# A change to a kernel

A Trainium2 kernel in Tile. Each change is traced through the code before it is run; then its result is given, and at the end why.

## The inputs

From the reference program:

~~~python
D_MODEL = 1024
BATCH = 1
SEQ = 512
DEPTH = 2
GRID_W = 64
CTX_LEN = 256
HEAD_DIM = 64
N_HEADS = D_MODEL // HEAD_DIM
HEADS_A = N_HEADS // 2
HEADS_B = N_HEADS - HEADS_A
GQA_GROUP = 4
KV_A = HEADS_A // GQA_GROUP
KV_B = HEADS_B // GQA_GROUP
WINDOW = 128
Q_BLOCK = 128
HEADS_C = D_MODEL // (2 * HEAD_DIM)
FFN_HIDDEN = ((8 * D_MODEL // 3 + 255) // 256) * 256
ROPE_THETA = 10000.0
EPS = 1e-6
NEG_INF = -1e30
N_EVEN = (DEPTH + 1) // 2
N_ODD = DEPTH // 2
EVEN_IN = (HEADS_A + 2 * KV_A + HEADS_B + 2 * KV_B) * HEAD_DIM
EVEN_OUT = (HEADS_A + HEADS_B) * HEAD_DIM
ODD_IN = 3 * 2 * HEADS_C * HEAD_DIM
ODD_OUT = HEADS_C * 2 * HEAD_DIM
kernel_name = "hybrid_dit_window_axial_diff_prefix"
_drawn_inputs = setup_inputs
def setup_inputs(seed: int = 0) -> dict:
    key = jax.random.key(seed)
    ks = jax.random.split(key, 26)
    f32 = jnp.float32
    def nrm(k, shape, s):
        return jax.random.normal(k, shape, f32) * s
    def gain(k, shape):
        return 1.0 + 0.02 * jax.random.normal(k, shape, f32)
    D, F, d = D_MODEL, FFN_HIDDEN, HEAD_DIM
    return {
        "x": nrm(ks[0], (BATCH, SEQ, D), 1.0),
        "c": nrm(ks[1], (BATCH, D), 1.0),
        "ctx": nrm(ks[2], (BATCH, CTX_LEN, D), 1.0),
        "c_ctx": nrm(ks[3], (D,), 1.0),
        "mod_w": nrm(ks[4], (DEPTH, D, 6 * D), 0.5 * D ** -0.5),
        "mod_b": nrm(ks[5], (DEPTH, 6 * D), 0.02),
        "norm_mix_w": gain(ks[6], (DEPTH, D)),
        "norm_ffn_w": gain(ks[7], (DEPTH, D)),
        "ev_w_in": nrm(ks[8], (N_EVEN, D, EVEN_IN), D ** -0.5),
        "ev_w_out": nrm(ks[9], (N_EVEN, EVEN_OUT, D), EVEN_OUT ** -0.5),
        "ev_qn_a": gain(ks[10], (N_EVEN, d)),
        "ev_kn_a": gain(ks[11], (N_EVEN, d)),
        "ev_qn_b": gain(ks[12], (N_EVEN, d)),
        "ev_kn_b": gain(ks[13], (N_EVEN, d)),
        "ev_sink_a": nrm(ks[14], (N_EVEN, HEADS_A), 0.5),
        "od_w_in": nrm(ks[15], (N_ODD, D, ODD_IN), D ** -0.5),
        "od_w_out": nrm(ks[16], (N_ODD, ODD_OUT, D), ODD_OUT ** -0.5),
        "od_qn": gain(ks[17], (N_ODD, d)),
        "od_kn": gain(ks[18], (N_ODD, d)),
        "od_lq1": nrm(ks[19], (N_ODD, d), 0.1),
        "od_lk1": nrm(ks[20], (N_ODD, d), 0.1),
        "od_lq2": nrm(ks[21], (N_ODD, d), 0.1),
        "od_lk2": nrm(ks[22], (N_ODD, d), 0.1),
        "od_subln": gain(ks[23], (N_ODD, 2 * d)),
        "ffn_w_in": nrm(ks[24], (DEPTH, D, 2 * F), D ** -0.5),
        "ffn_w_out": nrm(ks[25], (DEPTH, F, D), F ** -0.5),
    }
def setup_inputs(seed=0):
    import zlib
    import numpy as np
    out = dict(_drawn_inputs(seed))
    spreads = {}
    factors = {'norm_mix_w': 8.0,
     'norm_ffn_w': 6.625,
     'ev_qn_a': 8.0,
     'ev_kn_a': 8.0,
     'ev_qn_b': 8.0,
     'ev_kn_b': 8.0,
     'ev_sink_a': 8.0,
     'od_qn': 8.0,
     'od_kn': 8.0,
     'od_lq1': 8.0,
     'od_lk1': 8.0,
     'od_lq2': 37.516,
     'od_lk2': 8.0,
     'od_subln': 197.35}
    for name, (base, spread) in spreads.items():
        noise = np.random.default_rng([zlib.crc32(name.encode()), seed]).standard_normal(out[name].shape)
        drawn = base * np.exp(spread * noise) if base else spread * noise
        out[name] = __import__('jax').numpy.asarray(drawn.astype(out[name].dtype))
    for name, factor in factors.items():
        out[name] = (out[name] * factor).astype(out[name].dtype)
    return out
~~~

## The kernel

This version passes the check below. Parts that the changes do not touch are left out, as marked.

~~~python
# ... lines 1 to 5 stand in the diff
from concourse import mybir
from concourse._compat import with_exitstack
F32 = mybir.dt.float32
F32R = mybir.dt.float32r
BF16 = mybir.dt.bfloat16
AF = mybir.ActivationFunctionType
ALU = mybir.AluOpType
AX = mybir.AxisListType
AP = bass.AP
P = 128
D = 1024
KT = D // P
SEQ = 512
CTX = 256
NT = (SEQ + CTX) // P
NTX = SEQ // P
TOK = SEQ + CTX
HD = 64
FFN = 2816
NF = FFN // P
EPS = 1e-6
NEG = -1e30
GRID_W = 64
THETA = 10000.0
CTX_FIRST = (4, 5, 0, 1, 2, 3)
WBUF = 5
PBUF = 4
MODS0 = (0, 2, 2, 0)
LAM_INIT = 0.8 - 0.6 * math.exp(-0.3)
C_ID, C_S2, C_ONE, C_S4 = 0, 128, 130, 258
C_N = C_S4 + 4
def swap_pairs(ap):
    dims = [list(d) for d in ap.ap]
    step, n = dims[-1]
    return AP(ap.tensor, ap.offset + step, dims[:-1] + [[2 * step, n // 2], [-step, 2]])
def bc(ap, pos, n):
    dims = [list(d) for d in ap.ap]
    return AP(ap.tensor, ap.offset, dims[:pos] + [[0, n]] + dims[pos:])
def dram_rows(ap, n=P):
    return AP(ap.tensor, ap.offset, [[0, n]] + [list(d) for d in ap.ap])
@with_exitstack
def backbone(es: ExitStack, tc: tile.TileContext, x, c, ctx, c_ctx, mod_w, mod_b, norm_mix_w, norm_ffn_w,
             ev_w_in, ev_w_out, ev_qn_a, ev_kn_a, ev_qn_b, ev_kn_b, ev_sink_a,
             od_w_in, od_w_out, od_qn, od_kn, od_lq1, od_lk1, od_lq2, od_lk2, od_subln,
             ffn_w_in, ffn_w_out, consts, masks, rope, out):
    nc = tc.nc
    PSUM = bass.MemoryType.PSUM
    cp = es.enter_context(tc.tile_pool(name="cp", bufs=1))
    keep = es.enter_context(tc.tile_pool(name="keep", bufs=1))
    small = es.enter_context(tc.tile_pool(name="small", bufs=6))
    dram = es.enter_context(tc.tile_pool(name="dram", bufs=1, space=bass.MemoryType.DRAM))
    p_1 = es.enter_context(tc.tile_pool(name="p_1", bufs=1, space=PSUM))
    p_sc = None
    turn = {"acc": 0, "tr": 0, "sum": 0}
    def phase_pool(name, side="left", **kw):
        return tc.tile_pool(name=name, bufs=1, side=side, reuse_waits="tile", **kw)
    class Pool:
        def __init__(self, name, side="left", **kw):
            self.cm = phase_pool(name, side, **kw)
            self.pool = self.cm.__enter__()
        def close(self):
            self.cm.__exit__(None, None, None)
    def raw_tile(shape, name):
        return keep.tile(shape, F32, name=name, tag="raw", bufs=2)
    def acc_tile(name, n=512, one=None):
        if one is None:
            one = turn["acc"] = 1 - turn["acc"]
        return p_1.tile([P, 512], F32, name=name, tag=f"acc{one}")[:, :n]
    def z_tile(name, shape):
        return acc_tile(name).rearrange("p (k c) -> p k c", c=P)
    def tr_tile(name, shape, dt=F32, one=None):
        if one is None:
            one = turn["tr"] = 1 - turn["tr"]
        return p_1.tile(shape, dt, name=name, tag=f"tr{one}")
    @contextmanager
    def behind(*names):
        with ExitStack() as st:
            for name in names:
                if name in turn:
                    st.enter_context(tc.issue_after(turn[name].ins))
            yield
# ... lines 87 to 129 left out
    def mod_steps(l, part, n, new_tile, pool, bank, wide=None, room=("modr", 1)):
# ... lines 131 to 135 left out
        for pc in range(pieces):
            w = new_tile([P, kp, width], "modw")
# ... lines 138 to 146 left out
        yield
# ... lines 148 to 153 left out
    def mod_chunk(*args, **kw):
        for _ in mod_steps(*args, **kw):
            pass
    def mod_stream(groups, pool, bank):
# ... lines 158 to 163 left out
        def load(g, c, pc):
# ... lines 165 to 168 left out
            raws.append((g, c, pc, w))
        def products(g, c, pc, w):
            streams = c[3]
            if not pc:
                accs[c] = [pool.tile([P, width], F32, name="ma", tag="ma", bufs=6) for _ in range(streams)]
# ... lines 174 to 191 left out
            if pc and c == g[-1]:
                full.append(g)
        def sums(g):
            every = [acc for c in g for acc in accs.pop(c)]
# ... lines 196 to 202 left out
            yield
# ... lines 204 to 211 left out
        while pieces or raws or full or rows:
            if rows:
                for _ in rows.pop():
                    pass
            if full:
                rows.append(sums(full.pop()))
                next(rows[0])
            if len(raws) == 2 or not pieces and raws:
                with behind("evac"):
                    products(*raws.pop(0))
            if pieces:
                load(*pieces.pop(0))
            yield
# ... lines 225 to 258 left out
    def norm_steps(t, xt, l, f, pool, tags=(("nh", 2), ("nhc", 2)), room=None, bank=tr_tile, to=None, pool_scale=False):
# ... lines 260 to 262 left out
        halves = hc if isinstance(hc, list) else [hc[:, 0:4], hc[:, 4:8]]
# ... lines 264 to 271 left out
        yield
# ... lines 273 to 287 left out
    def norm_hT(*args, **kw):
        with tc.high_priority(300):
            for _ in norm_steps(*args, **kw):
                pass
    def unit(pool, views, shape, bufs, name, sub=None, new_tile=raw_tile):
        raw = new_tile(shape, name + "r")
        for dst, src in views(raw):
            turn["load"] = nc.sync.dma_start(dst, src)
        p_hi, p_lo = pool if isinstance(pool, tuple) else (pool, pool)
        hi = p_hi.tile(shape, F32R, name=name + "h", tag="whi", bufs=bufs)
        lo = p_lo.tile(shape, F32R, name=name + "l", tag="wlo", bufs=bufs)
        with behind("pool_scale"):
            nc.scalar.copy(hi, raw)
            (sub or nc.vector).tensor_sub(lo, raw, f32(hi))
        return hi, lo
# ... lines 303 to 310 left out
        w = pool.tile([P, 2, HD], F32, name="rw", tag="rw")
# ... lines 312 to 324 left out
        nc.sync.dma_start(rp, rope)
        n = nq + nk
        w = pool.tile([P, 2, 2, HD], F32, name="rw", tag="rw")
        nc.sync.dma_start(w[:, 0, 0, :], dram_rows(wq))
        nc.sync.dma_start(w[:, 0, 1, :], dram_rows(wk))
        nc.vector.tensor_scalar(w[:, 0, 0, :], w[:, 0, 0, :], HD ** -0.5, None, ALU.mult)
        for j in range(2):
            nc.vector.tensor_copy(w[:, 1, j, :].rearrange("p (a b) -> p a b", b=2), swap_pairs(w[:, 0, j, :]))
        tb = pool.tile([P, NTX, 2, n, HD], F32, name="rt", tag="rt")
        wc = pool.tile([P, n, HD], F32, name="rc", tag="rc")
        for j, h0, m in ((0, 0, nq), (1, nq, nk)):
            nc.vector.tensor_copy(wc[:, h0:h0 + m], bc(w[:, 0, j, :], 1, m))
            for i in range(2):
                wj = bc(bc(w[:, i, j, :], 1, m), 1, NTX)
                nc.vector.tensor_tensor(tb[:, :, i, h0:h0 + m], bc(rp[:, :, i, :], 2, m), wj, ALU.mult)
        return wc, tb
    def rotate_all(raw, h0, n, t, wc, tb, pool):
        sq = pool.tile([P, n * HD], F32, name="sq", tag="qz", bufs=2)
        nc.scalar.activation(sq, raw, AF.Square)
        ss = small.tile([P, n], F32, name="qss", tag="qss")
        nc.vector.tensor_reduce(ss, sq.rearrange("p (h d) -> p h d", d=HD), AX.X, ALU.add)
        r = rsqrt(ss, n, 1.0 / HD, "q")
        y = pool.tile([P, n, HD], F32, name="qy", tag="qy", bufs=2)
        rh = raw.rearrange("p (h d) -> p h d", d=HD)
        if t >= NTX:
            nc.vector.tensor_tensor(y, rh, wc[:, h0:h0 + n], ALU.mult)
            return y, r
        z = pool.tile([P, n, HD], F32, name="qz", tag="qz", bufs=2)
        nc.vector.tensor_tensor(z.rearrange("p h (a b) -> p (h a) b", b=2),
                                swap_pairs(raw), tb[:, t, 1].rearrange("p h (a b) -> p (h a) b", b=2), ALU.mult)
        nc.vector.tensor_tensor(y, rh, tb[:, t, 0], ALU.mult)
        nc.vector.tensor_add(y, y, z)
        return y, r
    def rotate(raw, nq, nk, t, w, tb, pool):
        n = nq + nk
        sq = pool.tile([P, n * HD], F32, name="sq", tag="qz", bufs=2)
        nc.scalar.activation(sq, raw, AF.Square)
        ss = small.tile([P, n], F32, name="qss", tag="qss")
        nc.vector.tensor_reduce(ss, sq.rearrange("p (h d) -> p h d", d=HD), AX.X, ALU.add)
        r = rsqrt(ss, n, 1.0 / HD, "q")
        y = pool.tile([P, n, HD], F32, name="qy", tag="qy", bufs=2)
        rh = raw.rearrange("p (h d) -> p h d", d=HD)
        parts = [p for p in ((0, 0, nq), (1, nq, nk)) if p[2]]
        if t >= NTX:
            for j, h0, m in parts:
                nc.vector.tensor_tensor(y[:, h0:h0 + m], rh[:, h0:h0 + m], bc(w[:, j, :], 1, m), ALU.mult)
            return y, r
        z = pool.tile([P, n, HD], F32, name="qz", tag="qz", bufs=2)
        for j, h0, m in parts:
            sn = tb[:, j, t, 1, :].rearrange("p (a b) -> p a b", b=2)
            nc.vector.tensor_tensor(z[:, h0:h0 + m].rearrange("p h (a b) -> p h a b", b=2),
                                    swap_pairs(rh[:, h0:h0 + m]), bc(sn, 1, m), ALU.mult)
            nc.vector.tensor_tensor(y[:, h0:h0 + m], rh[:, h0:h0 + m], bc(tb[:, j, t, 0, :], 1, m), ALU.mult)
        nc.vector.tensor_add(y, y, z)
        return y, r
    def project(ps, t, ws, c0, c1, ks=range(KT)):
        hs = [tile_T(j, t) for j in range(2)]
        for k in ks:
            whi, wlo = ws[k // 2]
            a, b = whi[:, k % 2, c0:c1], wlo[:, k % 2, c0:c1]
            nc.tensor.matmul(ps, hs[0][:, k, :], a, start=k == 0, stop=False)
            nc.tensor.matmul(ps, hs[0][:, k, :], b, start=False, stop=False)
            nc.tensor.matmul(ps, hs[1][:, k, :], a, start=False, stop=k == KT - 1)
    def residual(xt, ps, g, n, pool=None, eng=nc.vector, rb=2):
        tmp = ps if pool is None else pool.tile([P, 512], F32, name="rtmp", tag="rtmp", bufs=rb)
        nc.vector.tensor_mul(tmp, ps, g[:, n * 512:(n + 1) * 512])
        eng.tensor_add(xt[:, n * 512:(n + 1) * 512], xt[:, n * 512:(n + 1) * 512], tmp)
    def split(pool, src, shape, tag, bufs):
        hi = pool.tile(shape, F32R, name=tag + "h", tag=tag + "h", bufs=bufs)
        lo = pool.tile(shape, F32R, name=tag + "l", tag=tag + "l", bufs=bufs)
        turn[tag] = nc.scalar.copy(hi, src), nc.vector.tensor_sub(lo, src, f32(hi))
        return hi, lo
# ... lines 397 to 413 stand in the diff
        qs = {}
        yield qs, kT, vv
        for t in CTX_FIRST:
            ps = acc_tile("inps", 384, one=0) if b or t in CTX_FIRST[-2:] else p_sc.pool.tile([P, 1024], F32, name="inps", tag="sc", bufs=2)[:, :384]
            project(ps, t, ws, 0, 384, range(4))
            yield
            project(ps, t, ws, 0, 384, range(4, KT))
            raw = wp.tile([P, 384], F32, name="qkv", tag="qkv", bufs=2)
            nc.scalar.copy(raw, ps)
            nc.gpsimd.tensor_copy(vv[:, t, :], raw[:, 320:384])
            y, r = rotate(raw[:, 0:320], 4, 1, t, wc, tb, wp)
            nc.gpsimd.tensor_tensor(y, y, bc(r, 2, HD), ALU.mult)
            qd = wp.tile([P, 4, 2, HD], F32R, name="qd", tag="qd", bufs=2)
            nc.scalar.copy(qd[:, :, 0, :], y[:, 0:4])
            nc.vector.tensor_sub(qd[:, :, 1, :], y[:, 0:4], f32(qd[:, :, 0, :]))
            kd = wp.tile([P, 2, 2, HD], F32R, name="kd", tag="kd", bufs=2)
            kb = bc(y[:, 4, :], 1, 2)
            nc.scalar.copy(kd[:, 0], kb)
            nc.gpsimd.tensor_sub(kd[:, 1], kb, f32(kd[:, 0]))
            def turn_q(t=t, qd=qd):
# ... lines 434 to 440 stand in the diff
                pk = tr_tile("kpt", [P, 2, P], F32R)
                for j in range(2):
                    nc.tensor.transpose(pk[:, j, :], kd[:, j].rearrange("p a d -> p (a d)"), identr)
                nc.scalar.copy(kT[:, :, t * P:(t + 1) * P], f32(pk))
            later += [turn_q, turn_k]
            yield
    def attend0(b, t, state, o_t, sink, negsink, mp):
        qs, kT, vv = state
        isA = b < 2
        if t >= NTX:
            xt0, nx = 0, 0
        elif isA:
            xt0 = max(t - 1, 0)
            nx = min(t + 2, NTX) - xt0
        else:
            xt0, nx = 0, NTX
        n = CTX + nx * P
        k0, k1 = xt0 * P, (xt0 + nx) * P
        vt = [4, 5] + list(range(xt0, xt0 + nx))
        masks = []
        if isA and nx and t > 0:
            masks.append((t - 1 - xt0, 0))
        if isA and nx and t < NTX - 1:
            masks.append((t + 1 - xt0, 1))
        P4 = mp.tile([P, 4, TOK], F32, name="Pt", tag="Pt", bufs=2)
        Pt = [P4[:, h, :] for h in range(4)]
        for hp in range(2):
            nm = small.tile([P, 2], F32, name="nm", tag="nm")
            sm = small.tile([P, 2], F32, name="sm", tag="sm")
            hs = 4 * b + 2 * hp
            for hh in range(2):
                sc = p_sc.pool.tile([P, 1024], F32, name="sc", tag="sc", bufs=2)
                q = qs[t][:, 2 * hp + hh, :]
                for s0, c0, c1, last in ((256, SEQ, TOK, True), (512, k0, k1, not masks))[:2 if nx else 1]:
                    for j in range(2):
                        nc.tensor.matmul(sc[:, s0:s0 + c1 - c0], q, kT[:, j, c0:c1], start=j == 0, stop=bool(j and last))
                for a, (kk, mk) in enumerate(masks):
                    nc.tensor.matmul(sc[:, 512 + kk * P:512 + (kk + 1) * P], identb, maskb[:, mk, :],
                                     start=False, stop=a == len(masks) - 1)
                p = Pt[2 * hp + hh]
                s = sc[:, 256:256 + n]
                c1 = slice(hh, hh + 1)
                if isA:
                    mx = small.tile([P, 1], F32, name="mx", tag="mx")
                    nc.vector.tensor_reduce(mx, s, AX.X, ALU.max)
                    nc.vector.scalar_tensor_tensor(nm[:, c1], mx, -1.0, negsink[:, hs + hh:hs + hh + 1],
                                                   ALU.mult, ALU.min)
                else:
                    nc.vector.tensor_reduce(nm[:, c1], s, AX.X, ALU.max, negate=True)
                turn["exp"] = nc.scalar.activation(p[:, :n], s, AF.Exp, bias=nm[:, c1], accum_out=sm[:, c1])
                if not hh:
                    yield
            if isA:
                es_ = small.tile([P, 2], F32, name="es", tag="es")
                nc.gpsimd.tensor_add(es_, nm, sink[:, hs:hs + 2])
                nc.scalar.activation(es_, es_, AF.Exp)
                nc.vector.tensor_add(sm, sm, es_)
            rc = small.tile([P, 2], F32, name="rc", tag="rc")
            nc.vector.reciprocal(rc, sm)
            for hh in range(2):
                p = Pt[2 * hp + hh]
                nc.gpsimd.tensor_scalar(p[:, :n], p[:, :n], rc[:, hh:hh + 1], 1.0, ALU.mult, ALU.mult)
            yield
        av = acc_tile("av", 256, one=1)
        nk = n // P
        for kc in range(nk):
            pt = tr_tile("ppt", [P, 4, P], one=kc % 2)
            cs = slice(kc * P, (kc + 1) * P)
            for h in range(4):
                nc.tensor.transpose(pt[:, h, :], Pt[h][:, cs], ident)
            if kc % 2:
                nc.vector.tensor_copy(P4[:, :, cs], pt)
            else:
                nc.scalar.copy(P4[:, :, cs], pt)
            if kc % 2 or kc == nk - 1:
                yield kc == nk - 1
# ... lines 517 to 538 left out
    def weight1(h, u, wh, sub):
        def views(raw):
            for j in range(3):
                yield raw[:, :, j * P:(j + 1) * P], od_w_in[
                    0, u * 256:(u + 1) * 256, j * D + h * P:j * D + (h + 1) * P].rearrange("(j p) n -> p j n", p=P)
        return unit(wh, views, [P, 2, 384], WBUF, "wi", sub)
    class Proj1:
        def __init__(self, h, ws, tabs, wp, st, qp):
            self.h, self.ws, self.wp, self.qp = h, ws, wp, qp
            self.wc, self.tb = tabs
            self.kT = st.tile([P, 2, TOK], F32R, name="kT", tag="kT")
            self.vv = st.tile([P, NT, P], F32, name="vv", tag="vv")
# ... lines 551 to 553 left out
        def sums(self, t, ps, ks):
            project(ps[:, :self.width(t)], t, self.ws, 384 - self.width(t), 384, ks)
        def finish(self, t, ps):
            n, wp, kT, qs = self.width(t), self.wp.pool, self.kT, self.qs
            m, h0 = (n - P) // HD, 0 if t < NTX else 2
            raw = wp.tile([P, 384], F32, name="qkv", tag="qkv", bufs=4)
            nc.scalar.copy(raw[:, :n], ps[:, :n])
            nc.gpsimd.tensor_copy(self.vv[:, t, :], raw[:, n - P:n])
            y, r = rotate_all(raw[:, :n - P], h0, m, t, self.wc, self.tb, wp)
            nc.gpsimd.tensor_tensor(y, y, bc(r, 2, HD), ALU.mult)
            nq = m - 2
            if nq:
                qd = wp.tile([P, 2, 2, 2, HD], F32R, name="qd", tag="qd", bufs=3)
# ... lines 567 to 569 left out
            kd = wp.tile([P, 2, 2, HD], F32R, name="kd", tag="kd", bufs=3)
            nc.scalar.copy(kd[:, :, 0, :], y[:, nq:nq + 2])
            nc.gpsimd.tensor_sub(kd[:, :, 1, :], y[:, nq:nq + 2], f32(kd[:, :, 0, :]))
            def transposes():
                if nq:
# ... lines 575 to 578 left out
                    qt = self.qp.tile([P, 2, 2, P], F32R, name="qt", tag="qt", bufs=5)
                    nc.scalar.copy(qt, f32(pt))
                    qs[t] = qt
# ... lines 582 to 586 left out
    def attend1(h, t, state, o_t, nlam, subln, mp):
# ... lines 588 to 591 left out
        for a in range(2):
# ... lines 593 to 600 left out
            turn["exp"] = nc.scalar.activation(e, s, AF.Exp, bias=mx[:, a:a + 1], accum_out=sm[:, a:a + 1])
            E.append(e)
# ... lines 603 to 607 left out
        yield
# ... lines 609 to 620 left out
        yield
        av = acc_tile("av", P, one=1)
        for kc, PT in enumerate(pts):
            nc.tensor.matmul(av, PT, vv[:, vt[kc], :], start=kc == 0, stop=kc == NT - 1)
# ... lines 625 to 631 left out
    def out_units(wp, w_out, subs=(nc.gpsimd,), rooms=(raw_tile,)):
        for k in range(KT):
            def views(raw, k=k):
                yield raw, w_out[0, k * P:(k + 1) * P, :]
            yield unit(wp, views, [P, D], 8, "wo", subs[k % len(subs)], rooms[k % len(rooms)])
    class OutProj:
        def __init__(self, l, ws, o_t, xs, pool):
            self.l, self.ws, self.o_t, self.xs, self.g = l, ws, o_t, xs, {}
# ... lines 640 to 656 left out
        def sums(self, t, bank=None, pool=None, add=nc.vector, ns=range(2)):
            ohi, olo = tile_T(0, t), tile_T(1, t)
            for n in ns:
                ps = acc_tile("ops", one=bank)
                for k in range(KT):
                    a, b = (z[:, n * 512:(n + 1) * 512] for z in self.ws[k])
# ... lines 663 to 666 left out
    PRODUCTS = {"P1": ("G1", "B11", 0), "P2": ("G2", "B21", 2), "P3": ("S4", "B22", 1), "P4": ("U2", "T4", 0),
# ... lines 668 to 678 left out
        for th, after in (("1", (last_norm, differences)), ("2", (None, last_difference))):
# ... lines 680 to 682 left out
    def raw_quarters():
        wide = []
        def first_raw(name):
            i = QUARTERS.index(name) % 2
            if not i:
                wide.append(raw_tile([P, 2, 4, P], "wr"))
            return wide[-1][:, i]
        return first_raw
    def gate_up_blocks(l, N, H, order, first_raw, next_raw, ring, ahead, early, tmp, deep, hid, singles, z, after, done=None):
        raw, sums, ops, psum, tmps = {}, {}, {}, {}, {}
# ... lines 693 to 697 left out
        need = list(dict.fromkeys((f, uses(f, p)) for f, p in steps))
        loaded = 0
        lows = set()
        def load(f):
            nonlocal loaded
            while loaded <= min(f, NF - 1):
# ... lines 704 to 710 left out
        def source(n):
# ... lines 712 to 720 left out
            else:
                w = tr_tile("ws", [P, 4, P])
# ... lines 723 to 749 left out
        def product(f, p):
# ... lines 751 to 755 left out
            else:
                _, b, i = PRODUCTS[p]
# ... lines 758 to 774 left out
            elif p == "P5":
                copied("s5")
            elif p == "P6":
                copied("s2")
            elif p in ("P2", "P3"):
# ... lines 780 to 783 left out
            elif p == "P7":
                tmps[f, "c2"] = bank(f, 0)[:, N:2 * N] if N <= 256 else small_tile()
                nc.vector.tensor_add(tmps[f, "c2"], ps, tmps[f, "s5"])
            elif p == "P4":
# ... lines 788 to 793 left out
            elif p[:2] == "G2":
                tmps[f, "sg"] = small_tile()
                nc.scalar.activation(tmps[f, "sg"], ps, AF.Silu)
            elif p[:2] == "U2":
# ... lines 798 to 802 left out
        while n < len(QUARTERS) + 2:
            with behind(*((after,) if n >= len(early) else ())):
                operand(n)
            n += 1
        for s in order:
# ... lines 808 to 811 left out
            for _ in range(2 if i > 2 else 0):
# ... lines 813 to 815 left out
                elif n == len(early) + ahead:
# ... lines 817 to 823 left out
        held = 2
        g = [gate_row(0, 5, i, pool) for i in range(2)]
        for p, tiles in enumerate(((4, 5, 0), (1, 2, 3))):
# ... lines 827 to 865 left out
    def way_out1(xs, hidr, pool, places_w, places_h):
# ... lines 867 to 869 left out
        held = 4
        ready = {}
        def ready_hid(f):
            def views(raw):
                yield raw, ffn_w_out[1, f * P:(f + 1) * P, :]
# ... lines 875 to 880 left out
            else:
                w = [z.rearrange("p (k c) -> p k c", k=4) for z in unit(pool, views, [P, D], 5, "wd")]
# ... lines 883 to 895 left out
            for i in range(len(places)):
                sums(f, i)
        for f in range(NF - held, NF):
            ready_hid(f)
        for i, (t, n) in enumerate(places):
            for f in range(NF - held, NF):
                sums(f, i)
            residual(xs[t], banks[i], g, n)
            nc.sync.dma_start(out[0, t * P:(t + 1) * P, n * 512:(n + 1) * 512], xs[t][:, n * 512:(n + 1) * 512])
    class Pairs:
        def __init__(self):
            self.new = self.last = None
        def push(self, gen):
            self.flush()
            self.new, self.last = gen, self.new
            next(gen)
            if self.last:
                next(self.last)
        def step(self):
            next(self.new)
            self.flush()
        def flush(self):
            for _ in self.last or ():
                pass
            self.last = None
        def end(self):
            self.flush()
            for _ in self.new:
                pass
    class Staggered:
        def __init__(self):
            self.last = ()
        def push(self, gen):
            next(gen)
            self.flush()
            self.last = gen
        def flush(self):
            for _ in self.last:
                pass
            self.last = ()
    def start_tile(shape, name):
        return start.pool.tile(shape, F32, name=name, tag="mw", bufs=6)
    def start_mod(n):
        for part in range(2):
            mod_chunk(0, part, n, raw_tile if n == 3 and part == 0 else start_tile, start.pool, f"acc{part}", p_sc)
    p_sc = Pool("p_sc0", space=PSUM)
    wp = Pool("mw0", "right")
    xs = {t: load_x(t) for t in CTX_FIRST[:2]}
    start_mod(0)
    start_mod(1)
    xs.update({t: load_x(t) for t in CTX_FIRST[2:]})
    xT = start.pool.tile([P, KT, TOK], F32, name="xT")
    for t in CTX_FIRST:
        h = start.pool.tile([P, D], F32, name="nh", tag="nh", bufs=2)
        ss = small.tile([P, 1], F32, name="nss", tag="nss")
        nc.scalar.activation(h, xs[t], AF.Square, accum_out=ss)
        nc.vector.tensor_scalar(h, xs[t], rsqrt(ss, 1, 1.0 / D, "n"), None, ALU.mult)
        for g in range(2):
            pt = tr_tile("npt", [P, 4, P])
            for k in range(4):
                nc.tensor.transpose(pt[:, k, :], h[:, (4 * g + k) * P:(4 * g + k + 1) * P], ident)
            nc.scalar.copy(xT[:, 4 * g:4 * g + 4, t * P:(t + 1) * P], pt)
    start_mod(2)
    start_mod(3)
    for k in range(KT):
        for i, (s0, s1) in ((1, (SEQ, TOK)), (0, (0, SEQ))):
            nc.vector.tensor_scalar(xT[:, k, s0:s1], xT[:, k, s0:s1], aff[0][:, 0, k, i:i + 1],
                                    modc[0][:, 0, k, i:i + 1], ALU.mult, ALU.add)
        for s0, s1, ks in ((SEQ, TOK, slice(k - 1, k + 1)), (0, SEQ, slice(k, k + 1))):
            if s0 == 0 or k % 2:
                hi, lo = (cols_T(j, s0, s1)[:, ks, :] for j in range(2))
# ... lines 967 to 973 stand in the diff
    at = Pool("mix0")
    sink = at.pool.tile([P, 8], F32, name="sink")
    nc.sync.dma_start(sink, dram_rows(ev_sink_a[0]))
    negsink = at.pool.tile([P, 8], F32, name="negsink")
# ... lines 978 to 990 stand in the diff
    def scores0(i):
        if i not in attend:
            b, t = steps[i]
            attend[i] = attend0(b, t, state, o_t, sink, negsink, at.pool)
        next(attend[i])
    turned_all = set()
    def transposes0(i):
        if i in attend and i not in turned_all:
            if next(attend[i]):
                turned_all.add(i)
# ... lines 1001 to 1011 stand in the diff
                mod_runs.append(mod_steps(*mods.pop(0), raw_tile, at.pool, "acc0"))
                next(mod_runs[-1])
    def mod_ends():
        while mod_runs:
            for _ in mod_runs.pop(0):
# ... lines 1017 to 1066 stand in the diff
                if b == 1 and j == NT - 1:
                    mod_ends()
                    for k in range(2):
                        gate_mem(0, 2, k)
                if j == NT - 1:
                    state = nxt
                continue
            if t == 0:
                transposes0(i - 1)
                scores0(i)
                scores0(i)
                transposes0(i - 1)
                mod_ends()
                mod_run(1)
                scores0(i)
                transposes0(i - 1)
                scores0(i)
                values0(i - 1)
                mod_ends()
                wp.close()
                even.close()
# ... lines 1088 to 1113 stand in the diff
            values0(i - 1)
            if t == NT - 1:
                open_ctx()
            oproj.operand(t - 1)
        i = len(steps) - 1
        transposes0(i)
        oproj.sums(3, 0, ns=range(1))
        transposes0(i)
        transposes0(i)
        values0(i)
        oproj.operand(NT - 1)
        odd.close()
        at.close()
        half = TOK // 2
        nh_tiles = half // P
        blk = Pool("blk0")
        rawh = Pool("rawh0")
        b2 = [[blk.pool.tile([P, 4, half], F32R, name=f"b{kh + 1}2{j}") for j in range(2)] for kh in range(2)]
        rh = [rawh.pool.tile([P, 4, half], F32, name=f"rawh{kh}") for kh in range(2)]
        wide = rawh.pool.tile([P, 4 * half], F32, name="nhs")
        with behind("exp"):
            nc.scalar.activation(small.tile([P, 1], F32, name="nss", tag="nss"), neghalf[:, 0:1], AF.Silu)
        norms = {}
        def norm0(t):
            h = wide[:, :D].rearrange("p (k c) -> p k c", c=P)
            c0 = (t if t >= nh_tiles else NT - 1) * P - half
            to = {"to": lambda j, g: b2[g][j][:, :, c0:c0 + P]} if t >= nh_tiles else {}
            norms[t] = norm_steps(t, xs[t], 0, 1, None, room=(h, [z[:, :, c0:c0 + P] for z in rh]),
                                  bank=tr_tile if t < NT - 1 else z_tile, **to)
            with tc.high_priority(300):
                if t < NT - 1:
                    for _ in norms[t]:
                        pass
                else:
                    next(norms[t])
        oproj.sums(3, 1, ns=range(1, 2))
        norm0(2)
        oproj.sums(4, 0, ns=range(1))
        oproj.sums(4, 1, ns=range(1, 2))
        norm0(3)
        oproj.sums(5, 0, ns=range(1))
        norm0(4)
        oproj.sums(5, 1, ns=range(1, 2))
        norm0(5)
    opa.close()
    wp.close()
    p_sc.close()
    singles = Pool("singles0", space=PSUM)
    blkt = Pool("blkt0", "right")
    ring = Pool("ring0", "right")
    tmp = Pool("tmp0", "right")
    t13 = [[blkt.pool.tile([P, 4, half], F32R, name=f"t{i}{j}") for j in range(2)] for i in (1, 3)]
    rows4 = [z.rearrange("p k c -> p (k c)") for z in ctx_room([P, KT, TOK - SEQ], F32R, "hTt")]
    t2 = [z[:, :4 * half].rearrange("p (k c) -> p k c", c=half) for z in rows4]
    H = {f"B{kh + 1}1": [hT[j][0][:, 4 * kh:4 * kh + 4, 0:half] for j in range(2)] for kh in range(2)}
    H |= {"B12": b2[0], "B22": b2[1], "T1": t13[0], "T2": t2, "T3": t13[1], "T4": b2[0]}
    mods0 = []
    def last_norm():
        with tc.high_priority(300):
            for _ in norms[NT - 1]:
                pass
    def differences():
        t1 = wide.rearrange("p (k c) -> p k c", c=half)
        (h11, l11), (b12, b22) = (f32(z) for z in H["B11"]), rh
        with tc.high_priority(300):
            nc.vector.tensor_sub(t1, b12, h11)
            nc.gpsimd.tensor_sub(b12, b22, b12)
            nc.vector.tensor_sub(t1, t1, l11)
            split_into(H["T1"], t1)
            nc.vector.tensor_sub(b22, b22, t1)
            split_into(H["T2"], b22)
            split_into(H["T3"], b12)
    def last_difference():
# ... lines 1187 to 1193 left out
        mods0.append(Pool("mods0"))
# ... lines 1195 to 1199 left out
    def hid_store(f, th):
        nc.sync.dma_start(hidm[f][:, th * half:(th + 1) * half], stage.pop((f, th)))
# ... lines 1202 to 1205 left out
    groups.append([(1, 2, n, 1) for n in range(4)])
    streams = {}
    def mod_hook():
        if not streams:
            streams[0] = mod_stream(groups, mods0[0].pool, lambda: "acc1")
        if next(streams[0], True):
            if gates:
                gate_mem(*gates.pop(0), "acc1")
# ... lines 1214 to 1216 left out
    if True:
# ... lines 1218 to 1231 left out
        def finish_norm(t):
            def call():
                with tc.high_priority(300):
                    for _ in late_norms[t]:
                        pass
            return call
        def done0(t, n):
# ... lines 1239 to 1242 left out
            if t in (4, 5, 0):
                late_norms[t] = norm_steps(t, xs[t], 1, 0, out0.pool, (("nh", 2), ("nhc", 1)))
                with tc.high_priority(300):
                    next(late_norms[t])
# ... lines 1247 to 1252 left out
        def mod_hook1(p, f):
            turn["pass"] = p
            if f % 10 < 9 if p == 0 else f > 7:
                next(streams[1], None)
        ws1 = []
        def small_loads():
            ws1.append(lambda_rows(cp))
        def early_weight(u):
            return lambda: ws1.append(weight1(0, u, (whi.pool, wlo.pool), nc.gpsimd))
        hooks = {(1, 0): [open_ctx], (1, 3): [finish_norm(4)], (1, 5): [finish_norm(5)], (1, 7): [finish_norm(0)],
                 (1, 8): [small_loads], (1, 10): [lambda: ws1.append(head_tables(wt.pool, od_qn[0], od_kn[0], 2, 2))]}
# ... lines 1264 to 1269 left out
    wp = Pool("mw1", "right")
    wh = (whi.pool, wlo.pool)
    lqk, tabs = ws1[:2]
    del ws1[:2]
    fp.close()
    at = Pool("mix1")
# ... lines 1276 to 1279 left out
    def new_head(ws):
        h = len(state)
        state.append(Proj1(h, ws, tabs, wp, states[(7 - h) % 3].pool, at.pool))
    def halves():
        for h in range(1, 8):
            new_head([weight1(h, u, wh, nc.gpsimd) for u in range(4)])
            for t in CTX_FIRST:
                ps = acc_tile("inps", one=0)
                state[h].sums(t, ps, range(4))
                yield t
                state[h].sums(t, ps, range(4, KT))
                late.append((count + 5, state[h].finish(t, ps)))
                yield t
    todo = halves()
    def step():
        nonlocal count
        t = next(todo, None)
        count += 1
        return t
    def turned(always=False):
        if late and (always or late[0][0] <= count):
            late.pop(0)[1]()
    def last_norm0(t):
        h, hc = (raw_tile([P, KT, P], "nhc") if t == 2 and i else keep.tile([P, KT, P], F32, name="nh", tag="xo", bufs=6)
                 for i in range(2))
        with tc.high_priority(300):
            for _ in norm_steps(t, xs[t], 1, 0, None, room=(h, hc), pool_scale=True):
                pass
    if True:
# ... lines 1309 to 1314 left out
        def ready(t):
            late.append((0, first.finish(t, banks[t])))
# ... lines 1317 to 1336 left out
        with behind("load"):
# ... lines 1338 to 1345 left out
        def scores(i):
            h, t = divmod(i, NTX)
            attend[i] = attend1(h, t, state[h], o_t, nlam, subln, at.pool)
            next(attend[i])
        def transposed(i):
            next(attend[i])
        def values(i):
            if i in attend:
                for _ in attend.pop(i):
# ... lines 1355 to 1371 left out
        while late:
            turned(True)
        wp.close()
# ... lines 1375 to 1378 left out
        wp = Pool("w1", "right")
        scores(last + 1)
        units = out_units(wp.pool, od_w_out, (nc.gpsimd, nc.vector), (raw_tile, raw_tile, lambda shape, name:
                       wp.pool.tile(shape, F32, name=name, tag="wor", bufs=1)))
        ws = list(units)
# ... lines 1384 to 1388 left out
        oproj = OutProj(1, ws, o_t, xs, opa.pool)
# ... lines 1390 to 1408 left out
        def slot(name, pool, shape=(P, 4, SEQ), dtype=F32):
            return pool.pool.tile(list(shape), dtype, name=name, tag="hid", bufs=3)
        with behind("exp"):
# ... lines 1412 to 1415 left out
        def normed(t, stop=None):
# ... lines 1417 to 1419 left out
            with tc.high_priority(300):
                if stop:
                    next(norms[t])
                else:
                    for _ in norms[t]:
# ... lines 1425 to 1435 left out
    wp.close()
# ... lines 1437 to 1439 left out
    first.append(slot("first1", high, (P, 4, 4, P), F32R))
# ... lines 1441 to 1512 left out
_INS = ["x", "c", "ctx", "c_ctx", "mod_w", "mod_b", "norm_mix_w", "norm_ffn_w",
        "ev_w_in", "ev_w_out", "ev_qn_a", "ev_kn_a", "ev_qn_b", "ev_kn_b", "ev_sink_a",
# ... lines 1515 to 1517 left out
def kernel(**inputs):
    import concourse.bacc as _bacc
    import concourse.tile as _tile
    from concourse import mybir as _mybir
    from concourse.bass_utils import run_bass_kernel_spmd as _run
# ... lines 1523 to 1525 left out
    for name in _INS:
        a = np.ascontiguousarray(inputs[name])
        arrays[f"in_{name}_dram"] = a
        args.append(nc.dram_tensor(f"in_{name}_dram", a.shape, _mybir.dt.from_np(a.dtype), kind="ExternalInput").ap())
    for i, (shape, dtype) in enumerate(_OUTS):
        dt = _mybir.dt.from_np(np.dtype(dtype))
        args.append(nc.dram_tensor(f"out_{i}_dram", shape, dt, kind="ExternalOutput").ap())
# ... lines 1533 to 1537 left out
~~~

## The check

Each version is built for the chip and then run in the instruction-level simulator with its race detector on. The run must end, and the outputs must be finite and agree with the reference within bounds. A version can fail by a data race, a semaphore race, a deadlock, NaN or inf, wrong values, a read of memory that it has not written, or a refusal by the build. The simulator fills memory that was never written with NaN and refuses most reads of bytes that still belong to an earlier tile. Tile gives a tile its slot at its first write; tiles of one tag take their slots in the order in which the code first writes them, while other ready work may be reordered; a deadlock over slots is found when the kernel is built.

## Change 1, to the kernel above

~~~diff
--- before.py
+++ after.py
@@ -1,5 +1,6 @@
 import math
 from contextlib import ExitStack, contextmanager
+from itertools import islice
 import numpy as np
 import concourse.bass as bass
 import concourse.tile as tile
@@ -397,17 +398,15 @@
     def weights0(b, wp, subs, new_tile=raw_tile):
         qc, kc, vc = ((b * 256, 512 + 64 * b, 640 + 64 * b) if b < 2 else
                       (768 + (b - 2) * 256, 1280 + 64 * (b - 2), 1408 + 64 * (b - 2)))
-        ws = []
         for u in range(4):
             def views(raw, u=u):
                 for c0, c1, s in ((0, 256, qc), (256, 320, kc), (320, 384, vc)):
                     yield raw[:, :, c0:c1], ev_w_in[0, u * 256:(u + 1) * 256, s:s + c1 - c0].rearrange(
                         "(j p) n -> p j n", p=P)
-            ws.append(unit(wp, views, [P, 2, 384], WBUF, "wi", subs[u % len(subs)], new_tile))
-        return ws
+            yield unit(wp, views, [P, 2, 384], WBUF + 1, "wi", subs[u % len(subs)], new_tile)
     def tables0(j, tabs, wp):
         tabs[j] = rope_tables(wp, *((ev_qn_a[0], ev_kn_a[0]) if j == 0 else (ev_qn_b[0], ev_kn_b[0])))
-    def in_proj0(b, ws, tabs, wp, st, qp, later):
+    def in_proj0(b, ws, tabs, wp, st, later):
         wc, tb = tabs[b // 2]
         kT = st.tile([P, 2, TOK], F32R, name="kT", tag="kT")
         vv = st.tile([P, NT, HD], F32, name="vv", tag="vv")
@@ -434,7 +433,7 @@
                 pt = tr_tile("qpt", [P, 4, P], F32R)
                 for h in range(4):
                     nc.tensor.transpose(pt[:, h, :], qd[:, h].rearrange("p a d -> p (a d)"), identr)
-                qt = qp.tile([P, 4, P], F32R, name="qt", tag="qt", bufs=6)
+                qt = st.tile([P, 4, P], F32R, name="qt", tag="qt", bufs=6)
                 nc.scalar.copy(qt, f32(pt))
                 qs[t] = qt
             def turn_k(t=t, kd=kd):
@@ -967,7 +966,7 @@
                 nc.scalar.copy(hi, xT[:, ks, s0:s1])
                 (nc.gpsimd if s0 else nc.vector).tensor_sub(lo, xT[:, ks, s0:s1], f32(hi))
     mods = [(0, part, n) for part in (2, 3, 4) for n in range(4)]
-    ws = weights0(0, wp.pool, (nc.vector,), start_tile)
+    ws = list(weights0(0, wp.pool, (nc.vector,), start_tile))
     tabs = {}
     tables0(0, tabs, wp.pool)
     start.close()
@@ -978,13 +977,22 @@
     nc.vector.tensor_scalar(negsink, sink, -1.0, None, ALU.mult)
     odd = Pool("odd0")
     even = Pool("even0")
-    due = []
-    proj = in_proj0(0, ws, tabs, wp.pool, even.pool, wp.pool, due)
+    due, made = [], 0
+    proj = in_proj0(0, ws, tabs, wp.pool, even.pool, due)
     state = next(proj)
-    for _ in range(2 * NT - 4):
-        next(proj)
+    def half0(n=1):
+        nonlocal made
+        for _ in range(n):
+            while made % 2 and len(due) > 2:
+                due.pop(0)()
+            next(proj)
+            made += 1
+    def turned0():
         if len(due) > 2:
             due.pop(0)()
+    for _ in range(2 * NT - 4):
+        half0()
+        turned0()
     o_t = [keep.tile([P, KT, P], F32, name=f"o{t}", tag="xo", bufs=6) for t in range(NT)]
     steps = [(b, t) for b in range(4) for t in (CTX_FIRST if b < 3 else range(NT))]
     attend, mod_runs = {}, []
@@ -1001,11 +1009,6 @@
     def values0(i):
         for _ in attend.pop(i, ()):
             pass
-    def half0(n):
-        for _ in range(n):
-            if len(due) > 2:
-                due.pop(0)()
-            next(proj, None)
     def mod_run(n):
         for _ in range(n):
             if mods:
@@ -1017,50 +1020,40 @@
                 pass
     manual = tc.manual_schedule(engines={mybir.EngineType.PE})
     manual.__enter__()
-    HALVES = ((2, 2, 2, 4, 2, 4), (2, 2, 2, 2, 2, 2), (2, 2, 4, 2, 2, 0))
-    RUNS = ((0, 0, 1, 1, 1, 0), (0, 1, 1, 1, 1, 1), (0, 0, 0, 1, 1, 1))
+    HALVES = ((2, 2, 3, 3, 3, 3), (2, 2, 2, 2, 2, 2), (2, 2, 2, 3, 2, 1))
+    RUNS = ((0, 0, 0, 1, 0, 1), (1, 1, 1, 1, 1, 1), (0, 1, 1, 0, 0, 1))
+    units = weights0(1, wp.pool, (nc.gpsimd, nc.vector))
+    ws = [next(units) for _ in range(2)]
     if True:
         for i, (b, t) in enumerate(steps):
             j = i % NT
-            if j == 0 and b < 3:
+            if j == (0 if b else 2) and b < 3:
                 if b == 1:
                     tables0(1, tabs, wp.pool)
-                ws = weights0(b + 1, wp.pool, (nc.gpsimd, nc.vector))
-            if i == 0:
-                for n in range(2):
-                    scores0(i)
-                    scores0(i)
-                    half0(1)
-            if j == (0 if b else 2) and b < 3:
-                proj = in_proj0(b + 1, ws, tabs, wp.pool, (even if b % 2 else odd).pool,
-                                (wp if b % 2 else odd).pool, due)
+                ws += units
+                proj = in_proj0(b + 1, ws, tabs, wp.pool, (even if b % 2 else odd).pool, due)
                 nxt = next(proj)
+            if j == 4 and b < 2:
+                units = weights0(b + 2, wp.pool, (nc.gpsimd, nc.vector))
+                ws = [next(units) for _ in range(2)]
             if b < 3:
                 n = HALVES[b][j]
-                if j:
-                    scores0(i)
-                    mod_ends()
-                    scores0(i)
+                if i == 0:
+                    half0()
+                scores0(i)
+                mod_ends()
+                transposes0(i - 1)
+                scores0(i)
+                if i:
                     half0((n + 1) // 2)
-                    transposes0(i - 1)
-                    scores0(i)
-                    transposes0(i - 1)
-                    scores0(i)
-                    transposes0(i - 1)
-                    half0(n // 2)
-                    values0(i - 1)
-                elif i:
-                    scores0(i)
-                    mod_ends()
-                    scores0(i)
-                    transposes0(i - 1)
-                    scores0(i)
-                    transposes0(i - 1)
-                    scores0(i)
-                    half0(n // 2)
-                    transposes0(i - 1)
-                    values0(i - 1)
-                    half0(n // 2)
+                transposes0(i - 1)
+                scores0(i)
+                scores0(i)
+                half0(n // 2)
+                transposes0(i - 1)
+                turned0()
+                values0(i - 1)
+                turned0()
                 mod_run(RUNS[b][j])
                 while b == 2 and j == NT - 1 and due:
                     due.pop(0)()
@@ -1088,26 +1081,29 @@
                 wp = Pool("w0", "right")
                 opa = Pool("opa", "right")
                 xs = [None] * NT
-                units = out_units(wp.pool, ev_w_out, (nc.gpsimd, nc.vector))
+                units = out_units(wp.pool, ev_w_out, (nc.vector,))
                 ws = [next(units) for _ in range(2)]
                 oproj = OutProj(0, ws, o_t, xs, opa.pool)
                 continue
-            if t < 3:
-                with behind("exp"):
-                    ws += [next(units) for _ in range(3)]
             scores0(i)
+            with behind("exp"):
+                ws += islice(units, 1)
+            transposes0(i - 1)
             scores0(i)
             if t > 2:
+                with behind("exp"):
+                    ws += units
                 oproj.sums(t - 3, 0, ns=range(1))
             transposes0(i - 1)
             scores0(i)
-            transposes0(i - 1)
+            with behind("exp"):
+                ws += islice(units, 1)
             scores0(i)
-            transposes0(i - 1)
             if t == 4:
                 room = [z[:, 0] for z in ctx_room([P, 1, KT, P], F32, "nroom")]
             if t > 2:
                 oproj.sums(t - 3, 0, ns=range(1, 2))
+            transposes0(i - 1)
             if t > 3:
                 for _ in norm_steps(t - 4, xs[t - 4], 0, 1, None, room=room):
                     pass
~~~

### Trace

1. Hunks in order.
- Import of `islice`.
- `weights0` becomes a generator; tags `whi`/`wlo` in `wp` go from 5 to 6 slots. `in_proj0` loses `qp`.
- `qt` (tag `qt`, 6 slots, [P,4,128] F32R) moves from `qp` to `st`.
- The first `weights0` is wrapped in `list`.
- New `half0`/`turned0` with counter `made`; `next(proj)` has no default.
- Old `half0` removed.
- New `HALVES`, `RUNS`; two weight units per block made early; one common step order; touches `due`, `qkv`, `qd`, `kd`, `tr0/1`, `acc0/1`, `sc`, `raw`.
- Block 3: `out_units` subtracts on VectorE only; units drawn by `islice`; `transposes0` calls moved.

2. Does `next(proj)` overrun? A projection yields once for state, then 12 halves. Block 0: 8 in the prologue, step 0 gives `half0()` plus `half0(1)`, step 1 gives 1+1: 12. At j=2 `proj` is replaced, and 3+3+3+3 = 12. Row 1 sums to 12, row 2 to 2+2+2+3+2+1 = 12. No StopIteration, and `made` stays even at each replacement (12, 24, 36), so odd `made` always marks a second half.

3. Is `qs[t]` present when scored? Each second half appends two entries; `turned0` pops one if more than 2 wait; a second half first pops down to 2.
- Prologue: after made=4 `due` has 4, pop q4; made=5, pop k4; made=6 pop q5; 7 pop k5; 8 pop q0, leaving k0, q1, k1.
- Step 0 (t=4): scores need q4, k4, k5, all done. `half0(1)` pops k0, appends q2, k2; `turned0` twice pops q1, k1.
- Step 1 (t=5): halves append q3, k3; `turned0` pops q2, k2.
- Step 2 (t=0) reads kT tiles 0, 1: written. Halves made=12,13,14 append block 1's q4', k4'; `turned0` pops q3, k3.
- Step 4 (t=2) needs k3, written in step 2. Satisfied.

4. Block 1's entries before step 6. Step 3 (made 15,16,17): appends q5'k5' and, after popping q4', k4', appends q0'k0'; `turned0` pops q5', k5'. Step 4 appends tile 1, pops q0', k0'. Step 5 (made 21,22,23): appends tile 2, pops tile 1 before made=23, appends tile 3, `turned0` pops tile 2. Left: q3', k3'. Step 6 appends block 2's tile 4 and pops q3', k3'. k3' is first needed at step 10.

5. Blocks 2 and 3. Steps 6 to 11 each append one tile and pop the previous one, so q3'', k3'' remain after step 11 and pop in step 12. Block 2 is not windowed: its t=0 at step 14 reads all of kT, complete by then. Block 3: steps 12, 13, 14 one tile each; step 15 (made 42,43,44) tile 1 and half of tile 2; step 16 (45, 46) finishes tile 2 and starts tile 3; step 17 `half0(1)` finishes, `half0(0)` is empty, and `while b == 2 and j == NT - 1 and due` drains before step 18.

6. `qd`/`kd` have 2 slots. Before a second half writes them, `while made % 2 and len(due) > 2` leaves at most the previous tile's pair outstanding. The tile two back has been read earlier in the PE order, so its slot frees.

7. `qt`, `kT`, `vv` slots in `even`: block 2 reuses block 0's. Block 2's `vv` is first written in step 6's `half0(n // 2)` (made=25), but `values0(5)`, which presumably reads block 0's `vv`, is issued after it. Is that a cycle? The GpSimd `tensor_copy(vv[:, t, :], ...)` waits for the release of block 0's `vv`. The value matmuls of step 5 need step 5's probabilities, scaled on GpSimd in step 5, and transposes evacuated by ScalarE and VectorE. `manual_schedule` fixes PE only. On PE between that half and `values0(5)` stand the third `transposes0(5)`, which has nothing left to issue (nk=4), and `turned0` (q3', whose `qd` was made in step 5). None needs the stalled copy, so the wait resolves. The second `turned0` follows `values0`. The value lines of `attend0` (517 to 538) are left out.

8. Same check at step 12: block 3's `vv` in `odd` waits on `values0(11)`; the PE work between is q3'', which goes to `even`. Block 2's k4'' and q4'' pop in step 7, after block 0's last scores in step 5; all six block 0 `qt` are released. Block 3's tile 4 pops in step 13, after block 1's last scores in step 11. Six `qt` per block fit six slots.

9. Weight slots, 6 per tag. Block 0 holds 4; units 0, 1 of block 1 take slots 5 and 6 before the loop. `ws += units` at step 2 needs two of block 0's, released after step 1's last half. At step 4, `ws = [...]` rebinds the name, so the running projection keeps its list; four plus two is 6. At step 6 units 2, 3 wait for block 1's projection, finished in step 5. Steps 10 and 12 repeat this. Their first reader, range(4, KT), is issued later. `raw` has 2 slots shared with `mod_steps`; each unit's raw is read at once by copy and subtract, which at step 4 find free slots.

10. `transposes0` counts. `attend0` yields four times in scores; then nk=2 gives one yield (True), nk=4 two, nk=5 three (kc=1,3,4), nk=6 three. Three calls per step suffice, `turned_all` guards extras, and i-1=-1 is not in `attend`. `av` on `acc1` is taken in step i and closed by `values0(i-1)` before the next. Step 0's extra half for tile 2 uses `acc0` (`t in CTX_FIRST[-2:]`), so no `sc` slot is held across scores.

11. `RUNS` sums 2+6+3 = 11, plus `mod_run(1)` at t=0: 12 entries. Parts 2 (first four) start by step 7 (steps 3, 5, 6, 7), ended by `mod_ends()` long before `gate_mem(0, 2, k)` after step 11. `acc0` conflict? A run of `RUNS` starts at step end and ends before the next `half0`. With odd counts a projection is half open at the end of step 2 (made=15), step 4 (21), step 15 (45), step 16 (47). `RUNS` is 0 at [0][2], [0][4], [2][3], [2][4], and no run is open then. At step 0 `half0()` precedes `mod_ends()` with no run pending. The bank is never wanted twice.

12. Block 3 units: 2 at t=0, 2 at t=1, 2 at t=2, one by `islice` at t=3, then `ws += units` brings 8 before `oproj.sums(0, ...)`. `+=` extends the list `OutProj` holds. `tensor_sub` on VectorE into F32R from SBUF is the default form in `unit`. Three `transposes0` remain; at t=4 the third precedes `values0`.

13. Space per partition: `wp` gains 2×3072 = 6144 B and loses `qt` 6×2048 = 12288 B; `even` gains 12288 B. While `even` is open the net is +6144 B; during `start`, `wp` is no larger than before. The total cannot be formed, as pool lines are left out.

14. Weighing. No fault follows from the printed lines: counts, `due` order, slots and `acc0` all close. Possible but unshown: SBUF overflow from 6 KiB more, then a slot deadlock through the left-out mod lines. The riskiest new access is block 2's `vv` write ahead of `values0(5)`, closed because only `transposes0(i - 1)` and one `turned0()` stand between. The version is expected to pass.

Verdict before the run: it passes the check (chance of passing: 77 in 100).

### Result

The version passed the check.

## Why change 1 passed

A near version deadlocked:

~~~text
DeadlockException: Deadlock detected!
Tile rw_1813 (needed by I-1814, InstDMACopy from kernel.py::312) is waiting for a slot of tag 'rw' (without tag= or offset=, a tile's tag is its name) of pool 'mw0' (bufs=1); all of that tag's slots are held by rw_474.
Tile modw_1368 (needed by I-1369, InstDMACopy from kernel.py::138) is waiting for a slot of tag 'raw' of pool 'keep' (bufs=2); all of that tag's slots are held by modw_1147, modw_1153.
Tile mod_1146 (needed by I-1149, InstMatmult from kernel.py::143) is waiting for a slot of tag 'acc0' of pool 'p_1' (bufs=1); all of that tag's slots are held by inps_1117.
[cut]
~~~

From that version to this one (the hunks that bear on the fault; 4 others are left out):

~~~diff
--- before.py
+++ after.py
@@ -1021,5 +1022,5 @@
     manual.__enter__()
     HALVES = ((2, 2, 3, 3, 3, 3), (2, 2, 2, 2, 2, 2), (2, 2, 2, 3, 2, 1))
-    RUNS = ((0, 0, 1, 1, 1, 0), (0, 1, 1, 1, 1, 1), (0, 0, 0, 1, 1, 1))
+    RUNS = ((0, 0, 0, 1, 0, 1), (1, 1, 1, 1, 1, 1), (0, 1, 1, 0, 0, 1))
     units = weights0(1, wp.pool, (nc.gpsimd, nc.vector))
     ws = [next(units) for _ in range(2)]
~~~

The weak place is the one slot of PSUM tag `acc0` in `p_1` (bufs=1). `in_proj0` takes it as `acc_tile("inps", 384, one=0)` and holds it across the `yield` between its two halves. `mod_run` opens `mod_steps(..., "acc0")` at the end of a step. `manual_schedule` fixes the PE order. So by the code, a run must not start while `made` is odd.

With the new `HALVES`, `made` is 15, 21, 45 and 47 at the end of steps 2, 4, 15 and 16. `RUNS = ((0, 0, 0, 1, 0, 1), (1, 1, 1, 1, 1, 1), (0, 1, 1, 0, 0, 1))` is 0 at those four steps, and `mod_ends()` closes each run before the next `half0`.

The near version kept the old `RUNS`, which is 1 at all four. Its message shows `mod_1146` waiting for `acc0`, held by `inps_1117`, likely at step 2. The mod matmul stands on PE ahead of the second half, which must finish before the slot is freed. The waits on `raw` and `rw` likely follow from that stall. The kernel before the change had the same `RUNS`, but every `HALVES` entry was even. The build found this deadlock, so no program came of it.

On a chip. No chip run of this version is shown, and a pass in the simulator leaves that open.

The trace in hindsight. Step 11 decided it: it listed the half-open ends 15, 21, 45, 47 and matched them with the zeros in `RUNS`. 

Step 11 rested on the left-out lines of `mod_steps`; the near version's message confirms that a run takes `acc0`. Step 7 rested on the left-out value lines of `attend0`. Step 14 named the `vv` write as the riskiest access, while the near version broke at `acc0`. The pass settles the open doubts about the 6144 B of added SBUF and a slot deadlock in the mod lines.

To carry over. When a change alters how many halves of a split accumulation run per step under a fixed PE order, list the steps that end with the single-slot PSUM tag still held. Check that no other user of that tag is issued before the closing half.
